# A change to a kernel

A Trainium2 kernel in raw Bass. Each change is traced through the code before it is run; then its result is given, and at the end why.

## The inputs

From the reference program:

~~~python
D_MODEL = 1024
BATCH = 1
SEQ = 256
DEPTH = 2
N_HEADS = 16
HEAD_DIM = D_MODEL // N_HEADS
D_FF = ((8 * D_MODEL // 3 + 127) // 128) * 128
CONV_WIDTH = 3
Q_BLOCK = 128
N_MIXERS = 2
N_MOD = 6
RMS_EPS = 1e-6
N_SB_LAYERS = (DEPTH + 1) // 2
N_FOX_LAYERS = DEPTH // 2
GRID_W = 64
CTX_LEN = 256
N_MIXERS_2 = 4
NORM_EPS = 1e-6
ROPE_THETA = 10000.0
HEAD_DIM_2 = 64
BLOCK = 128
NEG_INF = -1e30
DIFF_HEADS = D_MODEL // (2 * HEAD_DIM_2)
DIFF_V_DIM = 2 * HEAD_DIM_2
DIFF_QK_WIDTH = 2 * DIFF_HEADS * HEAD_DIM_2
DIFF_V_WIDTH = DIFF_HEADS * DIFF_V_DIM
SHORT_CONV_W = 3
WIN_Q_HEADS = D_MODEL // HEAD_DIM_2
WIN_KV_HEADS = 4
WIN_GROUP = WIN_Q_HEADS // WIN_KV_HEADS
WINDOW = 128
SPAN = BLOCK + 2 * WINDOW
CONF_CONV_W = 31
D_FF_2 = -(-(8 * D_MODEL) // (3 * 256)) * 256
_drawn_inputs = setup_inputs
def setup_inputs(seed=0):
    out = dict(first_inputs(seed))
    for name, value in second_inputs(seed + 1).items():
        if name != "x":
            out[name + "_2"] = value
    return out
def setup_inputs(seed=0):
    import zlib
    import numpy as np
    out = dict(_drawn_inputs(seed))
    spreads = {}
    factors = {'g_ffn_post': 2.685,
     'b_conv': 6.979,
     'norm2_2': 3.083,
     'diff_q_norm_2': 8.0,
     'diff_k_norm_2': 8.0,
     'diff_lam_q1_2': 64.0,
     'diff_lam_k1_2': 64.0,
     'diff_lam_q2_2': 8.0,
     'diff_lam_k2_2': 8.0,
     'diff_subln_2': 5.291}
    for name, (base, spread) in spreads.items():
        noise = np.random.default_rng([zlib.crc32(name.encode()), seed]).standard_normal(out[name].shape)
        drawn = base * np.exp(spread * noise) if base else spread * noise
        out[name] = jnp.asarray(drawn.astype(out[name].dtype))
    for name, factor in factors.items():
        out[name] = (out[name] * factor).astype(out[name].dtype)
    return out
~~~

## The kernel

This version passes the check below. Parts that the changes do not touch are left out, as marked.

~~~python
import numpy as np
from contextlib import ExitStack
import concourse.bass as bass
from concourse import mybir
D, S, FF, H, P = 1024, 256, 2816, 16, 128
KT, FT = D // P, FF // P
EPS = 1e-6
NRAW, NSPL = 4, 6
LAYERS = 4
LAM_INIT = 0.8 - 0.6 * float(np.exp(-0.3 * 0))
NEG = -1e30
SM = {}
def _layout():
    at = 0
    for name, n in [(f"g{l}{k}", 8) for l in range(4) for k in "af"] + \
            [(f"gp{l}{k}", 8) for l in range(2) for k in "af"] + \
            [(f"b{l}{p}", 8) for l in range(4) for p in range(6)] + \
            [(f"wc{l}{k}", FT) for l in range(2) for k in range(3)] + [(f"bc{l}", FT) for l in range(2)] + \
# ... lines 19 to 24 left out
HALF = {}
# ... lines 26 to 28 left out
        HALF[key] = len(HALF)
def _order():
    start = {}
    for l in range(LAYERS):
# ... lines 33 to 45 left out
        elif l == 2:
            for g in range(6):
                half, kind = g // 3, g % 3
                for q in range(2):
                    _chunk("qkv2", 4 * kind + 2 * half + q, ("d", g, q, 0), ("d", g, q, 1))
# ... lines 51 to 54 left out
        for i in range(4):
            _chunk(f"wo{l}", i, ("wo", l, 2 * i), ("wo", l, 2 * i + 1))
# ... lines 57 to 60 left out
        for i in range(11):
            _chunk(f"down{l}", i, ("down", l, 2 * i), ("down", l, 2 * i + 1))
# ... lines 63 to 66 left out
CHUNK_OF = {n: (c, n - halves[0]) for c, (_, _, halves) in enumerate(CHUNKS) for n in halves}
# ... lines 68 to 86 left out
def _spread(groups, places, first=0, end=None):
    steps = [(l, p, j) for l, p in groups for j in range(8)][first:end]
    for i, step in enumerate(steps):
        MODS_AT.setdefault(places[i * len(places) // len(steps)], []).append(step)
def _plan():
    def heads(l, first, last):
        return [("head", l, s) for s in range(first, last)]
    def halves(first, last):
        return [("lo", n) for n in range(first, last)]
    _spread([(0, 2), (0, 3)], [("head", 0, s + d) for s in range(0, 12, 2) for d in (0, 1, 1)])
    _spread([(0, 4)], heads(0, 13, 17))
    _spread([(0, 5), (1, 1), (1, 0)], halves(START["ffn", 0] + 4, START["ffn", 0] + 46))
    _spread([(1, 2), (1, 3)], halves(START["ffn", 0] + 46, START["ffn", 0] + 66))
    _spread([(1, 4), (1, 5)], heads(1, 0, 16))
    _spread([(2, 1)], halves(START["ffn", 1] + 8, START["ffn", 1] + 46))
    _spread([(2, 0), (2, 2)], halves(START["ffn", 1] + 46, START["ffn", 1] + 64))
    _spread([(2, 3)], heads(2, 6, 10))
    _spread([(2, 4)], heads(2, 16, 19))
    _spread([(2, 5), (3, 1), (3, 0)], halves(START["ffn", 2] + 6, START["ffn", 2] + 44), 0, 20)
    _spread([(3, 0), (3, 2), (3, 3)], halves(START["ffn", 2] + 44, START["ffn", 2] + 62), 4, 24)
    _spread([(3, 4)], halves(START["mix", 3] + 6, START["ffn", 3] - 4))
    _spread([(3, 5)], halves(START["ffn", 3] + 8, START["ffn", 3] + 44))
_plan()
def _order_of_steps():
    steps = list(STEPS_FIRST)
# ... lines 112 to 117 left out
def _mod_counts():
    for l, p, j in _order_of_steps():
        for c in rows_of(l, p):
# ... lines 121 to 124 left out
            elif j == 7:
# ... lines 126 to 130 left out
def _gate_loads():
    for gate, after, then in (
            ((0, 2), ("wo", 0, 6), ("gate", 0, 0, 0)), ((0, 5), ("down", 0, 14), ("down", 0, 18)),
            ((1, 2), ("q", 1, 3, 0), ("k", 1, 3, 0)), ((1, 5), ("gate", 1, 7, 0), ("gate", 1, 9, 0)),
            ((2, 2), ("d", 4, 0, 0), ("d", 5, 0, 0)), ((2, 5), ("down", 2, 14), ("down", 2, 18)),
            ((3, 2), ("c", 2, 0), ("c", 3, 0)), ((3, 5), ("down", 3, 16), ("down", 3, 20))):
        GATE_OUT["w", CHUNK_OF[HALF[after]][0]] = gate
        GATE_IN["w", CHUNK_OF[HALF[then]][0]] = gate
# ... lines 139 to 158 left out
def build(nc, A, out):
# ... lines 160 to 162 left out
    with stack:
# ... lines 164 to 169 left out
        with nc.sbuf_tensor("att", [P, 10240], f32) as att, nc.sbuf_tensor("oHL", [P, 2, KT, S], f32r) as oHL:
            pass
        aHL = sb("aHL", [P, 2, FT, S], f32r)
        sb("fill", [P, 14336 - 2 * FT * S], f32)
# ... lines 174 to 177 left out
        hHL = sb("hHL", [P, KT, 2, S], f32r)
# ... lines 179 to 198 left out
        mat = stack.enter_context(nc.psum_tensor("mat", [P, 8, 512], f32))
# ... lines 200 to 204 left out
        s_half, s_prod, s_tile, s_tr, s_trc, s_gate_row = (sem(n) for n in (
            "s_half", "s_prod", "s_tile", "s_tr", "s_trc", "s_gate_row"))
# ... lines 207 to 209 left out
        s_step, s_mod, s_take, s_gate_out, s_gate_in = (sem(n) for n in (
            "s_step", "s_mod", "s_take", "s_gate_out", "s_gate_in"))
# ... lines 212 to 230 left out
        aH, aL = aHL[:, 0], aHL[:, 1]
        hH, hL = hHL[:, :, 0], hHL[:, :, 1]
        oH, oL = oHL[:, 0], oHL[:, 1]
        qT = att[:, 0:2048].rearrange("p (k t) -> p k t", k=8)
        kT = att[:, 2048:4096].rearrange("p (k t) -> p k t", k=8)
        v01 = att[:, 4096:6144].rearrange("p (t d) -> p t d", t=2)
        kT2 = att[:, 2048:6144].rearrange("p (k t) -> p k t", k=8)
        v2 = att[:, 6144:10240].rearrange("p (t d) -> p t d", t=4)
        cx = begin[:, 11264:13312].rearrange("p (t d) -> p t d", t=2)
        zs = [att[:, 6144 + 384 * i:6144 + 384 * i + 384] for i in range(4)]
        ws = [att[:, 6144 + 384 * i:6144 + 384 * i + 384] for i in range(4, 10)]
        def forget_w(h):
            return ws[h % 3]
        def forget_mask(h):
            return ws[3 + h % 3]
        def forget_sums_of(four):
            if four < 2:
                return xn[:, four, :]
            return tmp[:, 4 * four - 8:4 * four - 6, :].rearrange("p a b -> p (a b)")
        def forget_sums(h):
            return forget_sums_of(h // 4)[:, 256 * (h % 4):256 * (h % 4) + 256]
        tab_rope, tab_qkg, tab_lam = xn[:, 0, 0:512], xn[:, 0, 512:768], xn[:, 0, 768:1024]
        tab_prod = xn[:, 1, 0:128]
        start_loads = [begin[:, 2048 * i:2048 * i + 2048] for i in (0, 1, 2, 4, 5, 6)]
        pads = att[:, 0:1032].rearrange("p (b i t) -> p b i t", b=2, i=2)
        one_row = ones[0:H, 0:1].to_broadcast([H, S])
        pe, act, dve, pool, sp = nc.tensor, nc.scalar, nc.vector, nc.gpsimd, nc.sync
        def bank(b):
            return mat[:, b, :]
# ... lines 260 to 265 stand in the diff
            return PARTED_BANKS[(2 * j + up) % 3]
        def parted_count(l, j):
            return 11 * (l - PARTED[0]) + j
        def high_part(b):
            return mat[:, b:b + 2, 0:256]
        def low_part(b):
            return mat[:, b:b + 2, 256:512]
        def row_bank(l, p):
            return bank(4) if l in PARTED and p == 5 else bank(6)
        CTX_BANK = (5, 7, 4, 6)
        MOD_ROW = [6 * (b // 2) + 3 * (b % 2) for b in range(8)]
        MOD_AT = [0] + [max(FIN_AT[b // 2, 3 * (b % 2) + i, rows_of(b // 2, 3 * (b % 2) + i)[0]] for i in range(2))
                        for b in range(1, 8)]
        CTX_ROW, CTX_AT = 24, max(FIN_AT[2, 0, 2], FIN_AT[2, 1, 2])
        def post_stat(b, t, c):
            return st[:, 8 * (b % 6) + 2 * t + c:8 * (b % 6) + 2 * t + c + 1]
        def norm_sum(b, t, c):
            return st[:, 8 * (b % 6) + 4 + 2 * t + c:8 * (b % 6) + 4 + 2 * t + c + 1]
        def pair_by(b, t, p):
# ... lines 285 to 291 stand in the diff
                if t == 0:
# ... lines 293 to 301 stand in the diff
        for b in range(9):
            low, by_tile = 1 <= b <= 4, b in BY_TILE
            if b == 0:
                squares = [("x", 0, 1), ("x", 1, 1)]
            elif b == 8:
                squares = []
            elif by_tile:
                squares = [("o", 0, 0), ("o", 0, 1), ("x", 0, 0), ("x", 0, 1), ("o", 1, 1), ("x", 1, 0), ("x", 1, 1)]
            elif low:
                squares = [(kind, t, c) for t in range(2) for kind in "ox" for c in range(2)]
            else:
                squares = [("x", t, c) for t in range(2) for c in range(2)]
            for key in squares:
                SQ[(b,) + key] = len(SQ) + 1
                if b:
                    sums += 1 if key[2] == 0 else 2
                    POW[(b,) + key] = sums
            if b == 0:
                rows = ["xn0"]
            elif b == 8:
                rows = ["b00", "c00", "b01", "c01", "b10", "c10", "b11", "c11"]
            elif by_tile:
# ... lines 324 to 331 stand in the diff
                for kt in range(KT):
                    TMA[0, kt] = HH[0, kt] = HL[0, kt] = kt + 1
                TR[0, 0], TR[0, 1] = 1, 2
                continue
            if b == 8:
                continue
# ... lines 338 to 353 stand in the diff
                PROD["v", b // 2] = len(PROD) + 1
            for t, c in ((0, 0), (0, 1), (1, 0)):
                if not (b in BY_TILE and t):
                    PROD[b, t, c] = len(PROD) + 1
        def turned(b, t, p, copy=0):
            if pair_by(b, t, p) == "both":
                return TR[b, t, p, copy]
            return TR[b, t, p] if (b, t, p) in TR else TR[b, t, p + 1]
        UNIT = {key: u for u, key in enumerate(UNIT_LIST)}
        TILE = {}
        for g, t in UNIT_LIST:
            if t < UNITS[g] - 1:
                TILE[g, t] = len(TILE) + 1
        QKU, ROPV, ROPP = {}, {}, {}
        for g, t in UNIT_LIST:
            if g % 3 < 2:
                QKU[g, t] = len(QKU)
                if t < 2:
                    ROPV[g, t] = 2 * len(ROPV) + 2
                ROPP[g, t] = len(ROPP) + 1
        QK_LIST = list(QKU)
        def ends_group(u):
            return u < len(UNIT_LIST) and UNIT_LIST[u][1] == UNITS[UNIT_LIST[u][0]] - 1
        def unit_bank(u):
            return u % 2
        def unit_tile(i):
# ... lines 380 to 402 left out
        def sync_program():
            sp.dma_start(cB[:, 0, :], A["crow"][0:1, :].to_broadcast([P, D])).then_inc(s_cin[0], 16)
            for f, item in enumerate(FETCHES):
# ... lines 406 to 432 left out
                if item in GATE_IN:
# ... lines 434 to 436 left out
                    if l > 0:
                        sp.wait_ge(s_row, ROW[2 * l - 1 + gate % 2, "b11"])
# ... lines 439 to 443 left out
                if item == ("w", CHUNK_OF[HALF["v", 0, KT - 1]][0]):
# ... lines 445 to 460 left out
                if item == ("w", CHUNK_OF[HALF["gate", 1, 2, 0]][0]):
                    sp.wait_ge(s_half, HALF["wo", 1, KT - 1] + 1)
                    sp.dma_start(cx, A["ctx"].rearrange("o (t p) d -> p (o t) d", p=P)).then_inc(s_ctx, 16)
            sp.wait_ge(s_row, ROW[8, "c01"])
# ... lines 465 to 474 left out
        def boundary_product(first, b, ahead):
            for late in range(2):
                for i in range(2):
                    n = first + i
# ... lines 479 to 482 left out
                    for k in range(4 * late, 4 * late + 4):
# ... lines 484 to 487 left out
                        m = pe.matmul(o, wl[:, k, :], hH[:, k, :], start=False, stop=(k == KT - 1 and i == 1))
# ... lines 489 to 492 left out
        def parted_step(o, wh, wl, k):
# ... lines 494 to 497 left out
            return pe.matmul(o, wh, both_parts(k), start=False, stop=(k == KT - 1))
        def parted_boundary(first, b, ahead):
            for late in range(2):
                for i in range(2):
                    n = first + i
# ... lines 503 to 511 left out
        def parted_product(first, b):
            for i in range(2):
                n = first + i
                pe.wait_ge(s_lo, n + 1)
                wh, wl = (w.rearrange("p (k n) -> p k n", k=8) for w in split_weights(n))
                for k in range(KT):
                    m = parted_step(bank(b + i), wh[:, k, :], wl[:, k, :], k)
                m.then_inc(s_half, 1)
        def feature_product(first, b, between=None, tiles=2):
            for i in range(tiles):
                n = first + i
                pe.wait_ge(s_lo, n + 1)
                wh, wl = (w.rearrange("p (k n) -> p k n", k=8) for w in split_weights(n))
                o = bank(b)[:, 256 * i:256 * i + 256]
                for k in range(KT):
                    pe.matmul(o, wh[:, k, :], hH[:, k, :], start=(k == 0), stop=False)
                    pe.matmul(o, wh[:, k, :], hL[:, k, :], start=False, stop=False)
                    m = pe.matmul(o, wl[:, k, :], hH[:, k, :], start=False, stop=(k == KT - 1))
                m.then_inc(s_half, 1)
                if i == 0 and between:
                    between()
        def token_order(nk, groups, split=2):
            k0 = 0
            for i, n in enumerate(groups):
                ks = range(k0, k0 + 2 * n)
                k0 += 2 * n
                if i == len(groups) - 1 and split:
                    for t in range(2):
                        yield from ((k, t, c) for c in range(2) for k in ks) if t < split else ((k, t) for k in ks)
                elif n == 1 and k0 < nk:
                    yield from ((k, t) for k in ks for t in range(2))
                else:
                    yield from ((k, t) for t in range(2) for k in ks)
# ... lines 545 to 552 stand in the diff
                    if t == 0:
                        pe.wait_ge(s_lo, n + 1)
                    ready(k, t)
                wh, wl = split_weights(n)
                left, low = sH[:, k, P * t:P * t + P], sL[:, k, P * t:P * t + P]
                for c in chunks:
                    pe.matmul(bank(2 * t + c), left, wh[:, 512 * c:512 * c + 512], start=(k == 0), stop=False)
                for c in chunks:
                    pe.matmul(bank(2 * t + c), left, wl[:, 512 * c:512 * c + 512], start=False, stop=False)
                for c in chunks:
                    m = pe.matmul(bank(2 * t + c), low, wh[:, 512 * c:512 * c + 512], start=False,
                                  stop=(k == nk - 1))
                if t == 1 and chunks[-1] == 1:
                    m.then_inc(s_half, 1)
                elif k == nk - 1:
# ... lines 568 to 573 stand in the diff
                pe.wait_ge(s_row, ROW[b, f"xn{t}{p // 2}"])
                o, at = pair_bank(b, t, p, copy)
                for j in range(2):
# ... lines 577 to 585 stand in the diff
                gate_row(3, 2)
            for p in range(2):
                for copy in range(2):
                    transposes(b, 1, p, p, copy)
            pe.wait_ge(s_tmd, TMD[b, 0, 3])
            transposes(b, 1, 2, 3)
        def by_tile_begin(b):
            transposes(b, 0, 0, 0, 0)
            transposes(b, 0, 0, 0, 1)
            transposes(b, 0, 1, 1)
        def by_tile_second(b):
            pe.wait_ge(s_hh, HH[b, 0, 0])
            transposes(b, 1, 0, 1)
            pe.wait_ge(s_tmd, TMD[b, 0, 0])
            transposes(b, 1, 2, 3)
        def start_tile(k):
            return bank(4 + k // 2)[:, 256 * (k % 2):256 * (k % 2) + 256]
        def tensor_program():
            pe.wait_ge(s_const, 1)
            for t in range(2):
                if t == 0:
                    pe.wait_ge(s_row, ROW[0, "xn0"])
                else:
                    pe.wait_ge(s_xn1, 1)
                for k in range(KT):
                    m = pe.transpose(start_tile(k)[:, P * t:P * t + P], xn[:, t, P * k:P * k + P], ident[:, :])
                m.then_inc(s_tr, 1)
            for l in range(LAYERS):
                def o_ready(k, t):
                    if t == 0 and l < 2:
                        pe.wait_ge(s_ol, 8 * l + k + 1)
                    elif t == 0 and k % 2 == 0:
                        pe.wait_ge(s_ol, 16 + 4 * (l - 2) + k // 2 + 1)
                    if k == 0 and l == 0:
                        pe.wait_ge(s_w, 16 if t else 10)
                    if (k, t) == (0, 0) and l == 1:
                        pe.wait_ge(s_max, 24)
                        pe.wait_ge(s_w, H + 9)
                    if k == 0 and l == 2:
                        pe.wait_ge(s_ol, 16 + 2)
                    if k == 0 and l == 3:
                        pe.wait_ge(s_row, ROW[6, "b11"])
                order = token_order(KT, [1, 1, 1, 1] if l == 2 else [1, 1, 2])
                if l == 0:
                    order = [(k, 0) for k in range(6)] + [(k, 1) for k in range(4)] + \
                        [(k, 0, c) for c in range(2) for k in (6, 7)] + [(k, 1, c) for c in range(2) for k in range(4, 8)]
# ... lines 632 to 638 stand in the diff
                    tensor_differential(wo)
                else:
                    tensor_short_conv()
                for _ in wo:
                    pass
                tensor_boundary(2 * l + 1)
                for j in range(11):
                    if l in PARTED:
                        if j >= 2:
                            pe.wait_ge(s_usum, parted_count(l, j - 2) + 1)
                        if j == 0:
                            parted_boundary(HALF["gate", l, j, 0], parted_bank(j, 0), 2 * l + 1)
                        else:
                            parted_product(HALF["gate", l, j, 0], parted_bank(j, 0))
                        if j > 0:
                            pe.wait_ge(s_gsum, parted_count(l, j - 1) + 1)
                        parted_product(HALF["up", l, j, 0], parted_bank(j, 1))
                        continue
                    if j > 0:
                        pe.wait_ge(s_gconv, 2 * (11 * l + j))
                    if j == 0:
                        boundary_product(HALF["gate", l, j, 0], 4, 2 * l + 1)
                    else:
                        feature_product(HALF["gate", l, j, 0], 4)
                    if j > 0:
                        pe.wait_ge(s_mul, 11 * l + j)
                    feature_product(HALF["up", l, j, 0], 7)
                def a_ready(k, t):
                    if t == 0 and k % 2 == 0:
                        pe.wait_ge(s_al, 11 * l + k // 2 + 1)
                    if k == 0:
                        pe.wait_ge(s_row, ROW[2 * l + 1, "b11"])
                    if k == 0 and l in PARTED:
# ... lines 672 to 678 stand in the diff
                    tensor_boundary(6)
        def start_product(q):
            n = HALF["qk", q]
            pe.wait_ge(s_lo, n + 1)
            if q == 0:
                pe.wait_ge(s_spare, 1)
            wh, wl = (w.rearrange("p (k n) -> p k n", k=2) for w in split_weights(n))
            for i in range(2):
                k = 2 * q + i
                pe.wait_ge(s_hl, k + 1)
                for f in range(4):
                    o = bank((4, 7)[f // 2])[:, 256 * (f % 2):256 * (f % 2) + 256]
                    ws = slice(P * f, P * f + P)
                    pe.matmul(o, wh[:, i, ws], hH[:, k, :], start=(k == 0 and f % 2 == 0), stop=False)
                    pe.matmul(o, wh[:, i, ws], hL[:, k, :], start=False, stop=False)
                    m = pe.matmul(o, wl[:, i, ws], hH[:, k, :], start=False, stop=(k == KT - 1 and f % 2 == 1))
            m.then_inc(s_half, 1)
        def tensor_causal(l, wo):
            b = 2 * l
            def h_ready(k, t):
                if l == 0 and t == 0:
                    pe.wait_ge(s_hl, k + 1)
                if l > 0 and k % 2 == 0:
                    pe.wait_ge(s_hl, HL[b, t, k // 2])
                if k == 0 and l > 0:
                    pe.wait_ge(s_row, ROW[b, "b11" if t else "b01"])
            v = token_parts([HALF["v", l, k] for k in range(KT)], KT, token_order(KT, [3, 1] if l else [1, 1, 1, 1], 0), hH, hL,
                            h_ready, then={(0, 0): lambda: transposes(b, 0, 2, 3), (4, 0): lambda: by_tile_second(b)} if l
# ... lines 707 to 732 left out
            if l == 0:
                tensor_stick_last(wo)
            while l == 1 and at < H + 4:
                step(at)
                if 13 <= at < 18:
                    next(wo)
                    next(wo)
                if at == 18:
                    next(wo)
# ... lines 742 to 783 left out
        def tensor_stick_breaking(step):
# ... lines 785 to 791 left out
            elif pair > 0:
                stick_values(pair - 1)
        def tensor_stick_last(wo):
            stick_sums(5)
            stick_scores(6)
            next(wo)
            next(wo)
            stick_values(5)
            stick_scores(7)
            for _ in range(3):
                next(wo)
            stick_sums(6)
            next(wo)
            stick_sums(7)
            stick_values(6)
            next(wo)
# ... lines 808 to 843 left out
        def tensor_differential(wo):
            parts = {20: 1, 21: 1, 22: 1, 23: 1, 24: 1, 25: 2, 26: 1, 27: 2, 28: 2}
            for u in range(SLOTS):
                if u < len(UNIT_LIST):
                    tensor_unit(u)
                for _ in range(parts.get(u, 0)):
                    next(wo)
# ... lines 851 to 864 left out
        def tensor_unit(u):
            g, t = UNIT_LIST[u]
            tt, o = t % 2, bank(unit_bank(u))
            sH, sL = (hH, hL) if t < 2 else (oH, oL)
            if u == 0:
                pe.wait_ge(s_row, ROW[4, "b01"])
            if u >= 2:
                pe.wait_ge(s_dev, u - 1)
            for i in range(4):
# ... lines 874 to 881 left out
                for j in range(2):
                    k = 2 * i + j
                    left, low = sH[:, k, P * tt:P * tt + P], sL[:, k, P * tt:P * tt + P]
                    pe.matmul(o, left, wh[:, j, :], start=(k == 0), stop=False)
                    pe.matmul(o, left, wl[:, j, :], start=False, stop=False)
                    m = pe.matmul(o, low, wh[:, j, :], start=False, stop=(k == KT - 1))
                if t == UNITS[g] - 1:
                    m.then_inc(s_half, 1)
                elif i == 3:
# ... lines 891 to 905 left out
        def tensor_turn(g, t):
            i = QKU[g, t]
            if i == 0:
                pe.wait_ge(s_row, ROW[4, "b11"])
# ... lines 910 to 961 left out
        def tensor_short_conv():
            for j in range(4):
                for i, name in enumerate("cub"):
                    f = 3 * j + i
                    if f > 1:
# ... lines 967 to 969 left out
                        elif i_ == 1:
# ... lines 971 to 993 left out
        def scalar_pair(b, t, *pairs):
            for p in pairs:
                both = pair_by(b, t, p) == "both"
                o, at = pair_bank(b, t, p)
                act.wait_ge(s_tr, turned(b, t, p))
                act.wait_ge(s_mod, MOD_AT[b])
                for j in range(2):
                    kt, row = 2 * p + j, MOD_ROW[b]
                    y = hH[:, kt, P * t:P * t + P] if both else tmp[:, 2 * t + p // 2, 256 * (p % 2) + P * j:][:, 0:P]
                    m = act.activation(y, bank(o)[:, at + P * j:at + P * j + P], ACT.Identity,
                                       bias=modc[:, row, kt:kt + 1], scale=modc[:, row + 1, kt:kt + 1])
                m.then_inc(s_hh if both else s_tma, 1)
        def pair_tile(t, p):
            return tmp[:, 2 * t + p // 2, 256 * (p % 2):256 * (p % 2) + 256].rearrange("p (a b) -> p a b", a=2)
        def scalar_high(b, t, *pairs):
            for p in pairs:
                if pair_by(b, t, p) == "act":
                    act.wait_ge(s_tma, TMA[b, t, p])
                else:
                    act.wait_ge(s_tmd, TMD[b, t, p])
                act.activation(hH[:, 2 * p:2 * p + 2, P * t:P * t + P], pair_tile(t, p), ACT.Copy).then_inc(s_hh, 1)
        def wait_product(engine, b, t, c):
            if t == 1 and (c == 1 or b in BY_TILE):
# ... lines 1017 to 1019 left out
        def scalar_square(b, kind, t, c):
            whole = kind == "o" and b in BY_TILE and t == 1
            cs = slice(0, 1024) if whole else slice(512 * c, 512 * c + 512)
            if kind == "o":
                wait_product(act, b, t, c)
                src, y = (mat[:, 2:4, :], two(xn[:, 1, :])) if whole else (bank(2 * t + c), xn[:, t, cs])
            else:
                act.wait_ge(s_row, ROW[b, f"c{t}{c}"])
                src, y = x[:, t, cs], xn[:, t, cs]
            at = (post_stat if kind == "o" else norm_sum)(b, t, c)
            act.activation(y, src, ACT.Square, accum_out=at).then_inc(s_sq, 1)
            act.wait_ge(s_sq, SQ[b, kind, t, c])
            if c == 0:
                act.activation(at, at, ACT.Identity, bias=epsc[:, :], scale=1.0 / D).then_inc(s_pow, 1)
                return
            ahead = epsc[:, :]
            if not whole:
                act.wait_ge(s_pow, POW[b, kind, t, 0])
                ahead = (post_stat if kind == "o" else norm_sum)(b, t, 0)
            act.activation(at, at, ACT.Ln, bias=ahead, scale=1.0 / D).then_inc(s_pow, 1)
            act.wait_ge(s_pow, POW[b, kind, t, 1] - 1)
            act.activation(at, at, ACT.Exp, scale=-0.5).then_inc(s_pow, 1)
        def scalar_boundary(b, early=0):
            low = b <= 4
            if low:
                scalar_square(b, "o", 0, 0)
                hi(early)
                scalar_square(b, "o", 0, 1)
                hi(early)
            scalar_square(b, "x", 0, 0)
# ... lines 1050 to 1065 stand in the diff
                scalar_high(b, 1, p)
            if b == 3:
                gate_taken(1, 5)
            if b == 6:
                gate_taken(3, 2)
            hi(4)
        def scalar_by_tile(b):
            scalar_square(b, "o", 0, 0)
            scalar_square(b, "o", 0, 1)
            hi(1)
            scalar_square(b, "x", 0, 0)
            scalar_square(b, "x", 0, 1)
            hi(1)
            scalar_pair(b, 0, 0)
            scalar_square(b, "o", 1, 1)
            scalar_pair(b, 0, 1)
            scalar_high(b, 0, 1)
            if b == 2:
                hi(1)
            scalar_pair(b, 0, 2)
            scalar_high(b, 0, 2)
            if b == 2:
                scalar_square(b, "x", 1, 0)
                scalar_square(b, "x", 1, 1)
                hi(1)
            scalar_pair(b, 0, 3)
# ... lines 1092 to 1104 left out
        def scalar_program():
# ... lines 1106 to 1131 left out
            for l in range(LAYERS):
                if l < 2:
                    scalar_causal(l)
                elif l == 2:
# ... lines 1136 to 1159 left out
                elif l == 2:
                    scalar_boundary(6)
        def scalar_causal(l):
# ... lines 1163 to 1171 left out
            for t in range(2):
                if t == 0:
                    act.wait_ge(s_prod, PROD["v", l])
                else:
                    act.wait_ge(s_half, HALF["v", l, KT - 1] + 1)
# ... lines 1177 to 1214 left out
        def scalar_out(l, h):
# ... lines 1216 to 1222 left out
            act.activation(oH[:, h // 2, :], out_tile(h), ACT.Copy).then_inc(s_oh, 1)
# ... lines 1224 to 1234 left out
        def scalar_stick_breaking(step):
# ... lines 1236 to 1242 left out
            elif pair > 0:
# ... lines 1244 to 1306 left out
        def scalar_unit(u):
# ... lines 1308 to 1312 left out
            if g % 3 == 2:
                half = g // 3
                act.activation(v2[:, t, 512 * half:512 * half + 512], bank(unit_bank(u)), ACT.Copy).then_inc(s_dev, 1)
# ... lines 1316 to 1328 left out
        def scalar_ctx(t):
# ... lines 1330 to 1338 left out
            for g in range(2):
# ... lines 1340 to 1343 left out
                act.activation(oH[:, 4 * g:4 * g + 4, P * t:P * t + P],
                               ctx_tile(2 * t + g).rearrange("p (a b) -> p a b", a=4), ACT.Copy).then_inc(s_ch, 1)
        def scalar_turn(g, t):
            i, half = QKU[g, t], g // 3
            act.wait_ge(s_qkt, i + 1)
            dst = (qT if g % 3 == 0 else kT2)[:, 4 * half:4 * half + 4, P * t:P * t + P]
            act.activation(dst, bank(turn_bank(i)).rearrange("p (a b) -> p a b", a=4), ACT.Copy).then_inc(s_qke, 1)
        def scalar_diff_out(i):
            act.wait_ge(s_feat, i + 1)
            act.activation(oH[:, 2 * i:2 * i + 2, :], two(bank(OUT_BANK[i])), ACT.Copy).then_inc(s_oh, 1)
# ... lines 1354 to 1377 left out
        def scalar_short_conv():
            for j in range(4):
# ... lines 1380 to 1386 left out
                act.activation(oH[:, 2 * j:2 * j + 2, :], two(tmp[:, j % 3, :]), ACT.Copy).then_inc(s_oh, 1)
# ... lines 1388 to 1392 left out
        def scalar_parted(l, j):
# ... lines 1394 to 1407 left out
            act.activation(aH[:, 2 * j:2 * j + 2, :], two(y), ACT.Copy).then_inc(s_ah, 1)
        def scalar_ffn(l):
            for j in range(11):
# ... lines 1411 to 1432 left out
                act.activation(aH[:, 2 * j:2 * j + 2, :], two(y), ACT.Copy).then_inc(s_ah, 1)
# ... lines 1434 to 1445 left out
        def mod_step(l, p, j):
# ... lines 1447 to 1458 left out
            for c in rows_of(l, p):
# ... lines 1460 to 1462 left out
                last = c == rows_of(l, p)[-1]
                if not last and STEP_AT[l, p, j, c] > 2:
                    dve.wait_ge(s_step, STEP_AT[l, p, j, c] - 2)
                dve.scalar_tensor_tensor(out=src if last else prod[:, :], in0=src, scalar=1.0, in1=cB[:, c, :], op0=ALU.mult,
# ... lines 1467 to 1485 left out
        def start_columns(q):
            at = slice(2 * q, 2 * q + 2)
            b, g = ([SM[name][0] + 2 * q for name in names] for names in (("b00", "b01"), ("g0a",)))
# ... lines 1489 to 1497 left out
        def vector_pair(b, t, p):
            row, (o, at) = MOD_ROW[b], pair_bank(b, t, p, int(pair_by(b, t, p) == "both"))
            dve.wait_ge(s_tr, turned(b, t, p, 1))
            dve.wait_ge(s_mod, MOD_AT[b])
            for j in range(2):
                kt = 2 * p + j
                m = dve.tensor_scalar(pair_tile(t, p)[:, j], bank(o)[:, at + P * j:at + P * j + P],
                                      modc[:, row + 1, kt:kt + 1], modc[:, row, kt:kt + 1], ALU.mult, ALU.add)
            m.then_inc(s_tmd, 1)
        def vector_low(b, t, *pairs):
            for p in pairs:
                dve.wait_ge(s_hh, HH[b, t, p])
                if pair_by(b, t, p) == "both":
                    dve.wait_ge(s_tmd, TMD[b, t, p])
                at = (slice(None), slice(2 * p, 2 * p + 2), slice(P * t, P * t + P))
                dve.tensor_tensor(out=hL[at], in0=pair_tile(t, p), in1=hH[at].bitcast(f32), op=ALU.subtract
                                  ).then_inc(s_hl, 1)
        def vector_gated(b, t, c):
# ... lines 1516 to 1521 left out
            if b in BY_TILE and t == 1:
                m = dve.tensor_tensor(out=two(xn[:, 1, :]), in0=mat[:, 2:4, :], in1=two(gtb[:, g, :]), op=ALU.mult)
            else:
                cs = slice(512 * c, 512 * c + 512)
                m = dve.tensor_tensor(out=xn[:, t, cs], in0=bank(2 * t + c), in1=gtb[:, g, cs], op=ALU.mult)
            m.then_inc(s_row, 1)
        def vector_added(b, t, c):
            cs = slice(512 * c, 512 * c + 512)
            dve.wait_ge(s_row, ROW[b, f"b{t}1" if b in BY_TILE and t else f"b{t}{c}"])
            if b <= 4:
                dve.wait_ge(s_pow, POW[b, "o", t, 1])
                m = dve.scalar_tensor_tensor(out=x[:, t, cs], in0=xn[:, t, cs], scalar=post_stat(b, t, 1), in1=x[:, t, cs],
                                             op0=ALU.mult, op1=ALU.add)
            else:
                m = dve.tensor_tensor(out=x[:, t, cs], in0=x[:, t, cs], in1=xn[:, t, cs], op=ALU.add)
            m.then_inc(s_row, 1)
        def vector_scale(b, t):
            dve.wait_ge(s_pow, POW[b, "x", t, 1])
            for c in range(2):
                cs = slice(512 * c, 512 * c + 512)
                dve.tensor_scalar(xn[:, t, cs], x[:, t, cs], norm_sum(b, t, 1), None, ALU.mult).then_inc(s_row, 1)
        def vector_boundary(b, early=0):
            if b <= 4:
                vector_gated(b, 0, 0)
                lo(early)
                vector_gated(b, 0, 1)
                vector_added(b, 0, 0)
                vector_added(b, 0, 1)
# ... lines 1550 to 1555 stand in the diff
            else:
# ... lines 1557 to 1574 stand in the diff
        def vector_by_tile(b):
            vector_gated(b, 0, 0)
            vector_gated(b, 0, 1)
            vector_added(b, 0, 0)
            vector_added(b, 0, 1)
            lo(1)
            vector_scale(b, 0)
            vector_pair(b, 0, 0)
            vector_low(b, 0, 0)
            vector_gated(b, 1, 1)
            vector_low(b, 0, 1)
            lo(1)
            vector_added(b, 1, 0)
            vector_added(b, 1, 1)
            vector_low(b, 0, 2)
            if b == 2:
                lo(1)
                vector_scale(b, 1)
                lo(1)
                vector_low(b, 0, 3)
            else:
                vector_low(b, 0, 3)
                vector_scale(b, 1)
                lo(1)
            vector_pair(b, 1, 2)
            vector_low(b, 1, 0)
            vector_pair(b, 1, 3)
            vector_low(b, 1, 1, 2, 3)
# ... lines 1603 to 1607 left out
        def vector_program():
# ... lines 1609 to 1629 left out
            for l in range(LAYERS):
                if l < 2:
                    vector_causal(l)
                elif l == 2:
# ... lines 1634 to 1650 left out
                elif l == 2:
# ... lines 1652 to 1722 left out
        def vector_out(l, h):
# ... lines 1724 to 1726 left out
            dve.tensor_tensor(out=oL[:, h // 2, :], in0=out_tile(h), in1=oH[:, h // 2, :].bitcast(f32), op=ALU.subtract
# ... lines 1728 to 1824 left out
        def vector_ctx_low(t):
            for g in range(2):
                dve.wait_ge(s_ch, 2 * t + g + 1)
                at = (slice(None), slice(4 * g, 4 * g + 4), slice(P * t, P * t + P))
                dve.tensor_tensor(out=oL[at], in0=ctx_tile(2 * t + g).rearrange("p (a b) -> p a b", a=4),
                                  in1=oH[at].bitcast(f32), op=ALU.subtract).then_inc(s_cl, 1)
# ... lines 1831 to 1868 left out
        def vector_diff_out(i):
            dve.wait_ge(s_oh, 16 + i + 1)
            dve.tensor_tensor(out=oL[:, 2 * i:2 * i + 2, :], in0=two(bank(OUT_BANK[i])), in1=oH[:, 2 * i:2 * i + 2, :].bitcast(f32),
# ... lines 1872 to 1897 left out
        def vector_short_conv():
            dve.memset(att[:, 0:1032], 0.0).then_inc(s_pad, 1)
            dve.wait_ge(s_pad, 1)
            for j in range(4):
# ... lines 1902 to 1927 left out
                dve.tensor_tensor(out=oL[:, 2 * j:2 * j + 2, :], in0=yv, in1=oH[:, 2 * j:2 * j + 2, :].bitcast(f32),
                                  op=ALU.subtract).then_inc(s_ol, 1)
                lo(1)
        def vector_ffn(l):
            for j in range(11):
# ... lines 1933 to 1965 left out
                dve.tensor_tensor(out=aL[:, 2 * j:2 * j + 2, :], in0=y, in1=aH[:, 2 * j:2 * j + 2, :].bitcast(f32),
# ... lines 1967 to 2021 left out
def kernel(**inputs):
# ... lines 2023 to 2025 left out
    I = {k: np.asarray(v) for k, v in inputs.items() if k.startswith(("win_", "cf_")) is False}
# ... lines 2027 to 2035 left out
    for l in range(4):
# ... lines 2037 to 2039 left out
        if b == 0:
# ... lines 2041 to 2045 left out
            arrays[f"wo{l}"] = tok(I["w_o"][i])
            arrays[f"gate{l}"] = feat(I["w_ffn_gate"][i])
            arrays[f"up{l}"] = feat(I["w_ffn_up"][i])
            arrays[f"down{l}"] = tok(I["w_ffn_down"][i])
        else:
# ... lines 2051 to 2056 left out
            arrays[f"wo{l}"] = tok(I["diff_w_o_2"][0] if i == 0 else I["sc_w_out_2"][0])
            arrays[f"gate{l}"] = feat(I["ffn_w_gate_up_2"][i][:, :FF])
            arrays[f"up{l}"] = feat(I["ffn_w_gate_up_2"][i][:, FF:])
            arrays[f"down{l}"] = tok(I["ffn_w_down_2"][i])
# ... lines 2061 to 2110 left out
~~~

## The check

Each version is built for the chip and then run in the instruction-level simulator with its race detector on. The run must end, and the outputs must be finite and agree with the reference within bounds. A version can fail by a data race, a semaphore race, a deadlock, NaN or inf, wrong values, a read of memory that it has not written, or a refusal by the build. The simulator fills memory that was never written with NaN and refuses most reads of bytes that still belong to an earlier tile. The race detector takes semaphore waits and drains, with what follows from them, as order. Queue order serves between TensorE's matmuls and transposes, except in the row-tile case below; on another engine it does not order a compute instruction's write after an earlier compute instruction's read, whatever the distance. It also counts as data races, when nothing orders them, two engines on one PSUM bank and 32-partition quadrant, reads included; two matmuls from different row tiles of one tiling mode into one bank and quadrant; and two Pool instructions in which different Q7 cores both read or both write the same 16 partitions, the cores being counted from each operand's start partition. A wait on an engine's compute instruction covers its earlier compute instructions. Most reads of SBUF or PSUM bytes last written under another tensor's name are refused, padding included.

## Change 1, to the kernel above

~~~diff
--- before.py
+++ after.py
@@ -260,6 +260,7 @@
         def two(v):
             return v.rearrange("p (a b) -> p a b", a=2)
         BY_TILE = (2, 4)
+        TURNED_AHEAD = {1: 1, 3: 1, 6: 2, 7: 2}
         PARTED = (2, 3)
         PARTED_BANKS = (5, 0, 2)
         def parted_bank(j, up):
@@ -285,7 +286,7 @@
             if b in BY_TILE:
                 return "both" if (t, p) == (0, 0) else "act" if t == 0 or p < 2 else "dve"
             if t == 0:
-                return "act" if p < 2 else "dve"
+                return "act" if p == 0 else "dve"
             return "both" if p < 2 else "act"
         def pair_bank(b, t, p, copy=0):
             if b in BY_TILE:
@@ -293,9 +294,23 @@
                     return ((4, 6)[copy], 0) if p == 0 else (5, 0) if p == 1 else (7, 256 * (p - 2))
                 return (4, 256 * p) if p < 2 else (6, 256 * (p - 2))
             if t == 0:
-                return (4, 256 * p) if p < 2 else (7, 256 * (p - 2))
+                return (4 + p, 0) if p < 2 else (7, 256 * (p - 2))
             return (2 * p + copy, 0) if p < 2 else (7, 256 * (p - 2))
         PAIRS = [(0, p) for p in range(4)] + [(1, p) for p in range(4)]
+        def high_order(b):
+            if b in BY_TILE:
+                return PAIRS
+            if b == 5:
+                return [(0, 0), (1, 0), (0, 1), (1, 1), (0, 2), (0, 3), (1, 2), (1, 3)]
+            return [(0, 0), (0, 1), (0, 2), (1, 0), (1, 1), (0, 3), (1, 2), (1, 3)]
+        def low_order(b):
+            if b in BY_TILE:
+                return PAIRS
+            if b == 5:
+                return [(0, 0), (1, 0), (0, 1), (1, 1), (0, 2), (0, 3), (1, 2), (1, 3)]
+            return [(0, 0), (0, 1), (1, 0), (1, 1), (0, 2), (0, 3), (1, 2), (1, 3)]
+        def taken_order(b):
+            return [(0, 1), (1, 0), (0, 2), (1, 1), (0, 3)] if b == 5 else PAIRS
         SQ, POW, ROW, PROD = {}, {}, {}, {}
         TMA, TMD, HH, HL, TR = {}, {}, {}, {}, {}
         sums = 0
@@ -324,8 +339,10 @@
                 rows = ["b00", "b01", "c00", "c01", "xn00", "xn01", "b11", "c10", "c11", "xn10", "xn11"]
             elif low:
                 rows = ["b00", "b01", "c00", "c01", "xn00", "xn01", "b10", "b11", "c10", "c11", "xn10", "xn11"]
+            elif b == 5:
+                rows = ["b00", "c00", "b01", "c01", "b10", "c10", "b11", "c11", "xn00", "xn01", "xn10", "xn11"]
             else:
-                rows = ["b00", "c00", "b01", "c01", "b10", "c10", "xn00", "xn01", "b11", "c11", "xn10", "xn11"]
+                rows = ["b00", "c00", "b01", "c01", "xn00", "xn01", "b10", "c10", "b11", "c11", "xn10", "xn11"]
             for name in rows:
                 ROW[b, name] = len(ROW) + 1
             if b == 0:
@@ -338,16 +355,17 @@
             for t, p in PAIRS:
                 if pair_by(b, t, p) == "act":
                     TMA[b, t, p] = len(TMA) + 1
-                else:
+            for t, p in taken_order(b):
+                if pair_by(b, t, p) != "act":
                     TMD[b, t, p] = len(TMD) + 1
-            for t, p in PAIRS if by_tile else [(0, 0), (0, 1), (0, 2), (1, 0), (1, 1), (0, 3), (1, 2), (1, 3)]:
+            for t, p in high_order(b):
                 HH[b, t, p] = len(HH) + 1
-            for t, p in PAIRS if by_tile else [(0, 0), (0, 1), (1, 0), (1, 1), (0, 2), (0, 3), (1, 2), (1, 3)]:
+            for t, p in low_order(b):
                 HL[b, t, p] = len(HL) + 1
             for t, p in PAIRS:
                 if pair_by(b, t, p) == "both":
                     TR[b, t, p, 0], TR[b, t, p, 1] = len(TR) + 1, len(TR) + 2
-                elif p % 2 or (by_tile and (t, p) == (0, 1)):
+                elif p % 2 or (not by_tile and t == 0):
                     TR[b, t, p] = len(TR) + 1
         for b in range(1, 9):
             if b % 2 and b < 4:
@@ -545,8 +563,9 @@
         def token_product(*args, **kwargs):
             for _ in token_parts(*args, **kwargs):
                 pass
-        def token_parts(halves, nk, order, sH, sL, ready, then=None):
-            for k, t, *half in order:
+        def token_parts(halves, nk, order, sH, sL, ready, then=None, turned_ahead=None):
+            order = list(order)
+            for behind, (k, t, *half) in zip(range(len(order) - 1, -1, -1), order):
                 n = halves[k]
                 chunks = half or (0, 1)
                 if chunks[0] == 0:
@@ -568,6 +587,8 @@
                     m.then_inc(s_prod, 1)
                 if then and (k, t) in then:
                     then[k, t]()
+                if turned_ahead in TURNED_AHEAD and behind == TURNED_AHEAD[turned_ahead]:
+                    first_turned(turned_ahead)
                 yield k, t
         def transposes(b, t, first, last, copy=0):
             for p in range(first, last + 1):
@@ -577,9 +598,12 @@
                     m = pe.transpose(bank(o)[:, at + P * j:at + P * j + P], xn[:, t, (2 * p + j) * P:(2 * p + j + 1) * P],
                                      ident[:, :])
             m.then_inc(s_tr, 1)
+        def first_turned(b):
+            for p in range(4):
+                transposes(b, 0, p, p)
         def tensor_boundary(b):
-            transposes(b, 0, 0, 1)
-            transposes(b, 0, 2, 3)
+            if b not in TURNED_AHEAD:
+                first_turned(b)
             if b == 3:
                 gate_row(1, 5)
             if b == 6:
@@ -632,7 +656,8 @@
                 elif l == 1:
                     order = [(k, t) for k in range(4) for t in range(2)] + [(4, 0), (5, 0)] + \
                         [(k, 0, c) for c in range(2) for k in (6, 7)] + [(k, 1, c) for c in range(2) for k in range(4, 8)]
-                wo = token_parts(range(HALF["wo", l, 0], HALF["wo", l, 0] + KT), KT, order, oH, oL, o_ready)
+                wo = token_parts(range(HALF["wo", l, 0], HALF["wo", l, 0] + KT), KT, order, oH, oL, o_ready,
+                                 turned_ahead=2 * l + 1)
                 if l < 2:
                     tensor_causal(l, wo)
                 elif l == 2:
@@ -672,7 +697,8 @@
                         pe.wait_ge(s_gsum if t else s_usum, parted_count(l, 10 if t else 9) + 1)
                 if l != 1:
                     gate_row(l, 5)
-                token_product(range(HALF["down", l, 0], HALF["down", l, 0] + FT), FT, token_order(FT, [1] * 9 + [2], 1 if l < 2 else 2), aH, aL, a_ready)
+                token_product(range(HALF["down", l, 0], HALF["down", l, 0] + FT), FT, token_order(FT, [1] * 9 + [2], 1 if l < 2 else 2), aH, aL, a_ready,
+                              turned_ahead=2 * l + 2)
                 if l < 2:
                     by_tile_begin(2 * l + 2)
                 elif l == 2:
@@ -1050,16 +1076,29 @@
             scalar_square(b, "x", 0, 1)
             if low:
                 scalar_square(b, "o", 1, 0)
+                scalar_pair(b, 0, 0)
                 scalar_square(b, "o", 1, 1)
+                scalar_high(b, 0, 0, 1)
+                scalar_square(b, "x", 1, 0)
+                scalar_square(b, "x", 1, 1)
+                scalar_high(b, 0, 2)
+                scalar_pair(b, 1, 0, 1)
+            elif b == 5:
+                scalar_square(b, "x", 1, 0)
+                scalar_square(b, "x", 1, 1)
+                scalar_pair(b, 0, 0)
+                scalar_high(b, 0, 0)
+                scalar_pair(b, 1, 0)
+                scalar_high(b, 0, 1)
+                scalar_pair(b, 1, 1)
+                scalar_high(b, 0, 2)
+            else:
                 scalar_pair(b, 0, 0)
                 scalar_square(b, "x", 1, 0)
-            else:
-                scalar_square(b, "x", 1, 0)
-                scalar_pair(b, 0, 0)
-            scalar_square(b, "x", 1, 1)
-            scalar_pair(b, 0, 1)
-            scalar_high(b, 0, 0, 1, 2)
-            scalar_pair(b, 1, 0, 1)
+                scalar_high(b, 0, 0)
+                scalar_square(b, "x", 1, 1)
+                scalar_high(b, 0, 1, 2)
+                scalar_pair(b, 1, 0, 1)
             scalar_high(b, 0, 3)
             for p in (2, 3):
                 scalar_pair(b, 1, p)
@@ -1550,6 +1589,8 @@
                 lo(early)
                 vector_scale(b, 0)
                 vector_gated(b, 1, 0)
+                vector_pair(b, 0, 1)
+                vector_pair(b, 0, 2)
                 vector_gated(b, 1, 1)
                 vector_added(b, 1, 0)
                 vector_added(b, 1, 1)
@@ -1557,18 +1598,34 @@
                 for c in range(2):
                     vector_gated(b, 0, c)
                     vector_added(b, 0, c)
+                if b != 5:
+                    vector_scale(b, 0)
                 vector_gated(b, 1, 0)
                 vector_added(b, 1, 0)
-                vector_scale(b, 0)
+                if b != 5:
+                    vector_pair(b, 0, 1)
+                    vector_pair(b, 0, 2)
                 vector_gated(b, 1, 1)
                 vector_added(b, 1, 1)
-            vector_pair(b, 0, 2)
-            vector_pair(b, 0, 3)
-            vector_scale(b, 1)
-            vector_low(b, 0, 0, 1)
-            for p in range(2):
-                vector_pair(b, 1, p)
-                vector_low(b, 1, p)
+            if b == 5:
+                vector_scale(b, 0)
+                vector_pair(b, 0, 1)
+                vector_scale(b, 1)
+                vector_pair(b, 1, 0)
+                vector_low(b, 0, 0)
+                vector_low(b, 1, 0)
+                vector_pair(b, 0, 2)
+                vector_pair(b, 1, 1)
+                vector_low(b, 0, 1)
+                vector_low(b, 1, 1)
+                vector_pair(b, 0, 3)
+            else:
+                vector_pair(b, 0, 3)
+                vector_low(b, 0, 0, 1)
+                vector_scale(b, 1)
+                for p in range(2):
+                    vector_pair(b, 1, p)
+                    vector_low(b, 1, p)
             vector_low(b, 0, 2, 3)
             vector_low(b, 1, 2, 3)
             lo(4)
~~~

### Trace

1. The hunks, in the diff's order.
- `TURNED_AHEAD` names boundaries 1, 3, 6, 7 with distances 1, 1, 2, 2.
- `pair_by`: for the non-tile boundaries (1, 3, 5, 6, 7), pair (0,1) moves from ScalarE to VectorE.
- `pair_bank`: (0,0) stays in bank 4, (0,1) moves to bank 5, and (0,2) and (0,3) stay in bank 7 at columns 0 and 256.
- `high_order`, `low_order`, `taken_order` are new order tables for s_hh, s_hl, s_tmd.
- `ROW` lists change for b=5 and for b=6, 7.
- `TMD` is numbered by `taken_order`; `TR` gets one number for every t=0 pair of a non-tile boundary.
- `token_parts` takes `turned_ahead` and calls `first_turned` before the last one or two steps.
- `first_turned` makes four single-pair transposes; `tensor_boundary` calls it only for b=5.
- The wo and down products pass `turned_ahead`.
- `scalar_boundary` and `vector_boundary` are reordered.

2. Do the TMA and TMD counts match the issue order? For b=1, TMA numbers (0,0), (1,2), (1,3), and ScalarE issues those three in that order. TMD numbers (0,1), (0,2), (0,3), (1,0), (1,1), and VectorE issues the first two around `vector_gated(b, 1, 1)`, then (0,3), then the loop over p. For b=5, `taken_order` gives (0,1), (1,0), (0,2), (1,1), (0,3), the same as the printed VectorE calls. By-tile boundaries keep (0,0), (1,2), (1,3). The counts agree.

3. HH and HL. For b=1 the ScalarE order is high(0,0), high(0,1), high(0,2), pair(1,0), pair(1,1), high(0,3), high(1,2), high(1,3), equal to `high_order`. For b=5 it is (0,0), (1,0), (0,1), (1,1), (0,2), (0,3), (1,2), (1,3), also equal. b=6 and 7 give the first list again. VectorE's lows for b=5 are (0,0), (1,0), (0,1), (1,1), then (0,2), (0,3), (1,2), (1,3). For the others they are (0,0), (0,1), (1,0), (1,1), then the same tail. Both match `low_order`.

4. ROW and POW. For b=5, VectorE does b00 c00 b01 c01 b10 c10 b11 c11, then both scales, as listed. For b=6 and 7, `vector_scale(b, 0)` comes before `vector_gated(b, 1, 0)`, as listed. Squares for b=1 run o00 o01 x00 x01 o10 o11 x10 x11, which is the SQ order. A pair placed between two squares does not touch s_sq or s_pow.

5. Can the early transposes deadlock? With b=1, behind==1 falls after (6,1,c=1), and only (7,1,c=1) remains. PE then waits on xn00, which needs gated and added of t=0 and the squares of t=0. All those products were finished by earlier steps, and VectorE reaches `vector_scale(b, 0)` before `vector_gated(b, 1, 0)`. ScalarE reaches x01 before anything of t=1. With b=6 the stall leaves the last two c=1 steps; xn00 again needs only t=0 products. Waits inside `hi` and `lo` are left out. With NSPL = 6 and at least all but two halves of the product counted in s_half, four halves past the last one still have slots. No cycle shows in the printed lines.

6. Can bank 5 be overwritten too soon? For b=5 and 7 the next product's `parted_bank(0, 0)` is bank 5, holding pair (0,1). PE waits on `ROW[b, "xn10"]` before the t=1 transposes, and VectorE issues `vector_pair(b, 0, 1)` before `vector_scale(b, 1)`. A wait on the engine's later instruction covers the earlier one, so this read is ordered before the next product. Before b=6, bank 5 held the up product of j=10; the down product's last steps wait for `s_al`, so its consumers were passed. Earlier attention uses of bank 5 stand in left-out lines.

7. Bank 7 within t=0: who accesses it, and when? Take b=1. `first_turned` issues `transposes(b, 0, 2, 2)`: two transposes into bank 7, columns 0-255, then `m.then_inc(s_tr, 1)`. Immediately after comes `transposes(b, 0, 3, 3)`: its wait is `ROW[b, "xn01"]`, which the p=2 call had already met, and it writes bank 7, columns 256-511. Between the two calls PE waits for no consumer.

8. When may VectorE read pair (0,2)? `elif p % 2 or (not by_tile and t == 0)` gives (0,0), (0,1), (0,2), (0,3) four consecutive numbers, say T+1 to T+4. `turned(b, 0, 2)` finds `(b, 0, 2)` in TR and returns T+3. That count is reached when the p=2 transposes finish, with the two p=3 transposes still to run. Before the change TR held only p=3's number for this pair, and one increment followed all four transposes.

9. Does another wait on VectorE cover the p=3 transposes? The calls ahead are `vector_gated(b, 1, 0)`, `vector_pair(b, 0, 1)` and then `vector_pair(b, 0, 2)`. The first concerns the product of (1,0), whose step was issued before `first_turned`. The second waits for T+2. The third waits for T+3 and `MOD_AT[b]`, a count of modulation steps not produced by these transposes. `vector_gated(b, 1, 1)`, whose product follows `first_turned`, comes only afterwards. So the `tensor_scalar` reads of bank 7, columns 0-255, are unordered with PE's writes to bank 7, columns 256-511. In the other direction, PE's wait `TMD[b, 0, 3]` comes only before the t=1 transposes into bank 7.

10. Do disjoint columns excuse it? No. The Trainium skill's PSUM page states that a collision is per bank and 32-partition quadrant, that other addresses in the same bank still collide, and that semaphores must guard by bank. Both accesses span all 128 partitions. The checker counts this pair as a data race.

11. Is it the same at other boundaries? For b=3, 6 and 7 the same calls stand in the same order. For b=5, `vector_pair(b, 0, 2)` follows `vector_pair(b, 1, 0)`, which waits for a t=1 transpose issued after p=3, so there it is ordered. Banks 4 and 5 hold one t=0 pair each, so their separate increments are safe. The t=1 pairs (1,2), (1,3) still share one increment through `TR[b, 1, 3]`.

12. Weighing. The count tables are consistent and the early waits show no cycle. The operands stay legal: VectorE and ScalarE read PSUM and write SBUF. What remains is the unordered pair in bank 7, met first at boundary 1: `vector_pair(1, 0, 2)` against `transposes(1, 0, 3, 3)`. It holds on every schedule for an ordering-based detector. The forecast is a data race.

Verdict before the run: it fails with a data race (chance of passing: 8 in 100).

### Result

The version failed with a data race.

~~~text
PsumBankConflict: PSUM bank conflict (core 0): DVE READ(mat) and the earlier PE WRITE(mat) both use PSUM bank 7, partitions 0-31, and nothing orders them: the earlier instruction is PE instruction #758 and engine DVE is only synchronized with PE instructions through #756.
Prior Instruction I-1557 :  PE Matmult out=[dt.float32@mat_set+3968:[[4096, 128], [1, 128]]] in=[dt.float32@ident_set:[[128, 128], [1, 128]], dt.float32@xn_set+896:[[2048, 128], [1, 128]]] start_tensor_calc=True stop_tensor_calc=True is_transpose=True tile_size=(128, 128) tile_position=(0, 0)  update:S[s_tr]++1
Current Instruction I-12532 : DVE TensorScalarPtr wait:S[s_mod]>=17 out=[dt.float32@tmp_set+512:[[3584, 128], [1, 128]]] in=[dt.float32@mat_set+3584:[[4096, 128], [1, 128]], dt.float32@modc_set+36:[[208, 128], [1, 1]], dt.float32@modc_set+28:[[208, 128], [1, 1]]] op0=AluOpType.mult reverse0=False op1=AluOpType.add reverse1=False apply_transpose=False is_tensor_scalar_addr=False is_scalar_tensor_tensor=False is_tensor_tensor_scan=False negate_second_output=False 
~~~

## Trying a fix

Steps 7 to 9 found it: `mat_set+3968` is PE #758, the last p=3 transpose; DVE reads `mat_set+3584` ordered only through #756, the last p=2 transpose. Pairs (0,2) and (0,3) need one increment after bank 7's four transposes, with `TR` numbered accordingly.

~~~diff
--- before.py
+++ after.py
@@ -366,5 +366,5 @@
                 if pair_by(b, t, p) == "both":
                     TR[b, t, p, 0], TR[b, t, p, 1] = len(TR) + 1, len(TR) + 2
-                elif p % 2 or (not by_tile and t == 0):
+                elif p % 2 or (not by_tile and (t, p) == (0, 0)):
                     TR[b, t, p] = len(TR) + 1
         for b in range(1, 9):
@@ -600,6 +600,7 @@
             m.then_inc(s_tr, 1)
         def first_turned(b):
-            for p in range(4):
+            for p in range(2):
                 transposes(b, 0, p, p)
+            transposes(b, 0, 2, 3)
         def tensor_boundary(b):
             if b not in TURNED_AHEAD:
~~~

`turned(b, 0, 2)` now falls through to `TR[b, 0, 3]`, reached only when all four bank 7 transposes are done. Each non-tile boundary makes three t=0 increments and has three `TR` numbers, so later counts agree; banks 4 and 5 keep their early increments. Between the p=2 and p=3 transposes PE waits only for `ROW[b, "xn01"]`, already met at p=2, so VectorE's later wait adds no cycle. The remaining risk is a second fault hidden by the first, likely an earlier use of bank 4, 5 or 7 in left-out lines. Chance of passing: 82 in 100.

The patched version passed the check.

The pass confirms that one increment for pairs (0,2) and (0,3) orders bank 7's reads and that the new counts agree; the patched version was not run on a chip. It cures the fault, giving up only the early release of (0,2). A separate bank for one of the two pairs would be another cure, if left-out uses allow it. No run tested either edit alone.

## Why change 1 failed

What decides is that PSUM accesses by two engines must be ordered per bank and 32-partition quadrant, whatever the columns. The rule stands in the Trainium skill's PSUM page and in the stated check. Before the change, `transposes(b, 0, 2, 3)` with its single increment protected these lines. By that page an overlap on a chip raises `PSUM_COLLISION` and mostly gives wrong reads, so a chip is exposed too.

The trace in hindsight. The forecast was right. Steps 7 to 9 decided it, and step 12 names the pair that the run reported. Step 2 is false in "VectorE issues the first two around `vector_gated(b, 1, 1)`": both pairs stand before that call, after `vector_gated(b, 1, 0)`, as step 9 has it; the counts are unaffected.

Step 5's remark on slots and `hi`/`lo` waits, and step 6 on earlier uses of bank 5, rest on left-out lines. The failing run stopped at boundary 1, so it does not settle them. The patched version keeps the early transposes and bank 5, and its pass answers both doubts for the simulator. No run shows the same race at boundaries 3, 6 and 7 (step 11); the patch regroups those too.

To carry over. When a change splits a group of PSUM writes into pieces with separate semaphore increments, check which pieces share a bank and quadrant. If another engine's reader is released by the first piece, either it must wait for the last piece there, or the later pieces must wait for the reader, even when the columns are disjoint.
